# A change to a kernel

A Trainium2 kernel in raw Bass. Each change is traced through the code before it is run; then its result is given, and at the end why.

## The inputs

From the reference program:

~~~python
D_MODEL = 1024
BATCH = 1
SEQ = 256
DEPTH = 4
N_MIXERS = 3
EPS = 1e-6
D_FF = -(-8 * D_MODEL // (3 * 256)) * 256
FOURIER_GROUP = 128
N_FOURIER_GROUPS = D_MODEL // FOURIER_GROUP
S5_GROUP = 16
S5_GROUPS = D_MODEL // S5_GROUP
S5_STATE = 64
S5_DT_MIN = 1e-3
S5_DT_MAX = 1e-1
HEAD_DIM = 64
HEADS_PER_GROUP = D_MODEL // HEAD_DIM
DILATED_GROUPS = ((128, 1), (512, 4), (2048, 16))
N_ATTN_GROUPS = len(DILATED_GROUPS)
N_ATTN_HEADS = N_ATTN_GROUPS * HEADS_PER_GROUP
QKV_WIDTH = N_ATTN_GROUPS * 3 * HEADS_PER_GROUP * HEAD_DIM
ATTN_OUT = HEADS_PER_GROUP * HEAD_DIM
NUM_BUCKETS = 32
MAX_DISTANCE = 1024
N_LAYERS_A = (DEPTH + 2) // 3
N_LAYERS_B = (DEPTH + 1) // 3
N_LAYERS_C = DEPTH // 3
DEPTH_2 = 2
N_EVEN = (DEPTH_2 + 1) // 2
N_ODD = DEPTH_2 // 2
NORM_EPS = 1e-6
RG_W = D_MODEL
RG_BLOCKS = 8
RG_BLOCK_W = RG_W // RG_BLOCKS
RG_C = 8.0
CONV_WIDTH = 4
MLA_HEADS = 8
MLA_NOPE = 128
MLA_ROPE = 64
MLA_V = 128
MLA_QK = MLA_NOPE + MLA_ROPE
Q_LORA = 512
def setup_inputs(seed=0):
    out = dict(first_inputs(seed))
    for name, value in second_inputs(seed + 1).items():
        if name != "x":
            out[name + "_2"] = value
    return out
def setup_inputs(seed=0):
    import zlib
    import numpy as np
    out = dict(_drawn_inputs(seed))
    spreads = {}
    factors = {'s5_lambda_re': 200.0,
     'attn_q_gain': 4.298,
     'attn_k_gain': 4.552,
     'norm_mix_post_2': 3.776,
     'norm_ffn_pre_2': 3.037,
     'norm_ffn_post_2': 4.602,
     'rg_gate_a_b_2': 200.0,
     'rg_gate_x_b_2': 64.0,
     'mla_q_norm_2': 8.0,
     'mla_kv_norm_2': 6.646,
     'gdn_norm_2': 184.38,
     'rg_conv_b_2': 8.0}
    for name, (base, spread) in spreads.items():
        noise = np.random.default_rng([zlib.crc32(name.encode()), seed]).standard_normal(out[name].shape)
        drawn = base * np.exp(spread * noise) if base else spread * noise
        out[name] = jnp.asarray(drawn.astype(out[name].dtype))
    for name, factor in factors.items():
        out[name] = (out[name] * factor).astype(out[name].dtype)
    return out
~~~

## The kernel

This version passes the check below. Parts that the changes do not touch are left out, as marked.

~~~python
import math
from contextlib import ExitStack
import numpy as np
import concourse.bass as bass
from concourse import mybir
F32 = mybir.dt.float32
F32R = mybir.dt.float32r
I32 = mybir.dt.int32
ALU = mybir.AluOpType
ACT = mybir.ActivationFunctionType
AX = mybir.AxisListType
P = 128
T = 256
# ... lines 14 to 23 left out
ROUND = 1.5 * 2.0 ** 23
TWO_PI = 6.283185
# ... lines 26 to 62 left out
def round_item(k, act, used, i=0):
# ... lines 64 to 68 left out
    act.activation(k.hi[:, item % CUT, :], k.raw[:, item % RAW, :], ACT.Copy).then_inc(k.item_rounded, 1)
def cut_item(k, engine, used, i=0):
# ... lines 71 to 74 left out
    engine.tensor_tensor(k.lo[:, item % CUT, :], k.raw[:, item % RAW, :], k.hi[:, item % CUT, :].bitcast(F32), ALU.subtract)\
# ... lines 76 to 92 left out
class Parts:
# ... lines 94 to 105 left out
    def scalar(self, act):
        for j in range(self.kt):
# ... lines 108 to 112 left out
            else:
                act.activation(self.pair[0][:, j, :], self.full()[:, j, :], ACT.Copy).then_inc(self.k.cut_round.s, 1)
# ... lines 115 to 125 left out
    def low(self, engine, j, signal):
        engine.wait_ge(self.k.cut_round.s, self.b_r + j + 1)
        engine.tensor_tensor(self.pair[1][:, j, :], self.full()[:, j, :], self.pair[0][:, j, :].bitcast(F32), ALU.subtract)\
# ... lines 129 to 134 left out
def norm(k, src, kt, gain_col, dst, width, times=1.0, pair=None, slot=0, add_to=None, side=None):
# ... lines 136 to 138 left out
    with nc.sbuf_tensor("norm_sq" + tag, [P, kt, T], F32) as sq, nc.Block() as block:
# ... lines 140 to 143 left out
        def _(act):
# ... lines 145 to 147 left out
            act.activation(k.root[:, :], k.ps[:, 0, 0:T], ACT.Sqrt, scale=times / width,
                           bias=eps[:, 0:1]).then_inc(k.root_done.s, 1)
# ... lines 150 to 156 left out
        def _(dve):
            dve.wait_ge(k.root_done.s, b_root + 1)
            dve.reciprocal(k.rs[:, slot, :], k.root[:, :]).then_inc(k.norm_done.s, 1)
            if not pair:
                dve.wait_ge(k.norm_done.s, b_inv + 1)
                for j in range(kt):
                    dve.scalar_tensor_tensor(dst[:, j, :], src[:, j, :], k.vec[:, gain_col + j:gain_col + j + 1],
                                             k.rs[:, slot, :], ALU.mult, ALU.mult).then_inc(k.norm_out.s, 1)
                    if add_to is not None and j % 2:
                        dve.wait_ge(k.norm_out.s, b_n + j)
                        dve.tensor_tensor(add_to[:, j - 1, :], add_to[:, j - 1, :], dst[:, j - 1, :], ALU.add)
        if add_to is not None:
            @block.gpsimd
            def _(pool):
                for j in range(1, kt, 2):
                    pool.wait_ge(k.norm_out.s, b_n + j + 1)
                    pool.tensor_tensor(add_to[:, j, :], add_to[:, j, :], dst[:, j, :], ALU.add)
# ... lines 174 to 262 left out
def swiglu(k, src, out, parts):
# ... lines 264 to 274 left out
    with k.nc.sbuf_tensor(f"silu{first}", [P, 2, T], F32) as silu, k.nc.sbuf_tensor(f"hidden{first}", [P, 2, T], F32) as hidden, \
            k.nc.sbuf_tensor(f"hidden_h{first}", [P, 2, T], F32R) as hid_h, \
            k.nc.sbuf_tensor(f"hidden_l{first}", [P, 2, T], F32R) as hid_l, \
# ... lines 278 to 323 left out
        def _(dve):
            parts.vector(dve)
            def step(i, b):
# ... lines 327 to 332 left out
                dve.tensor_tensor(hid_l[:, b % 2, :], hidden[:, b % 2, :], hid_h[:, b % 2, :].bitcast(F32), ALU.subtract)\
# ... lines 334 to 351 left out
def fourier(k, first=False):
    nc = k.nc
    with nc.sbuf_tensor(f"dft_hf{k.used}", [P, 2, 2, 2 * P], F32) as hf, \
            nc.sbuf_tensor(f"dft_h{k.used}", [P, KT, T], F32R) as f_h, nc.sbuf_tensor(f"dft_l{k.used}", [P, KT, T], F32R) as f_l:
# ... lines 356 to 359 left out
        with nc.Block() as block:
# ... lines 361 to 364 left out
                def over_features(g):
                    if g >= 2:
                        pe.wait_ge(k.dft1_out.s, b_c + g - 1)
                    for a in range(2):
                        mm = pe.matmul(k.ps[:, g % 2, a * T:(a + 1) * T], k.h[:, g, a * P:(a + 1) * P], dft,
                                       start=True, stop=True)
                    mm.then_inc(k.dft1_done.s, 1)
                over_features(0)
                for g in range(KT):
                    if g + 1 < KT:
                        over_features(g + 1)
                    pe.wait_ge(k.dft1_out.s, b_c + g + 1)
                    if g >= 2:
                        pe.wait_ge(k.dft2_low.s, b_l + g - 1)
                    for a in range(2):
                        pe.matmul(k.ps[:, 2 + g % 2, 0:T], hf[:, g % 2, a, 0:P], cs[:, a, :], start=(a == 0), stop=False)
                        mm = pe.matmul(k.ps[:, 2 + g % 2, 0:T], hf[:, g % 2, a, P:2 * P], ns[:, a, :], start=False,
                                       stop=(a == 1))
                    mm.then_inc(k.dft2_done.s, 1)
            def low(dve, g):
                dve.wait_ge(k.dft2_out.s, b_o + g + 1)
                dve.tensor_tensor(f_l[:, g, :], k.ps[:, 2 + g % 2, 0:T], f_h[:, g, :].bitcast(F32), ALU.subtract)\
                   .then_inc(k.dft2_low.s, 1)
            @block.vector
            def _(dve):
                for g in range(KT):
                    dve.wait_ge(k.dft1_done.s, b_f + g + 1)
                    if g >= 2:
                        dve.wait_ge(k.dft2_done.s, b_s + g - 1)
                    dve.tensor_copy(hf[:, g % 2, :, :], k.ps[:, g % 2, :].rearrange("p (a n) -> p a n", a=2))\
                       .then_inc(k.dft1_out.s, 1)
                    if g:
                        low(dve, g - 1)
                low(dve, KT - 1)
            @block.scalar
            def _(act):
                for g in range(KT):
                    act.wait_ge(k.dft2_done.s, b_s + g + 1)
                    act.activation(f_h[:, g, :], k.ps[:, 2 + g % 2, 0:T], ACT.Copy).then_inc(k.dft2_out.s, 1)
                    if first and g < CUT:
                        round_item(k, act, START - CUT + g)
        for s in (k.dft1_done, k.dft1_out, k.dft2_done, k.dft2_out, k.dft2_low):
            s.n += KT
        linear(k, (f_h, f_l), KT, KT, dve_out=residual(k))
SG, SP_, SN = 64, 16, 64
# ... lines 410 to 416 stand in the diff
        def sb(name, shape, dt=F32):
            return ctx.enter_context(nc.sbuf_tensor(name, shape, dt))
        lam = sb("lam", [P, 3, ST])
        w = sb("s5_w", [P, 12, ST])
        dt_, r, y, th, sn, cs_, ar, ai, m2, cr, ci, t0 = (w[:, j, :] for j in range(12))
        bT = sb("s5_bT", [P, 2, 2, KT, 2, SN])
        cT = sb("s5_cT", [P, 3, ST, 2, SP_])
        yd = sb("s5_yd", [P, KT, T])
        even_odd = const(k, "b_half")
        c_half = const(k, "c_half")
        V = k.s5v
        A = k.s5a
        with nc.sbuf_tensor("s5_b_raw", [P, 2, 2, KT, SN], F32) as b_raw, \
                nc.sbuf_tensor("s5_c_raw", [P, 2, ST, SP_], F32) as c_raw:
            def side(sp):
                sp.dma_start(lam[:, :, :], k.ins["s5_lam"]).then_inc(k.side_here.s, 16)
                sp.dma_start(b_raw[:, :, :, :, :].rearrange("p a b c d -> p (a b c d)"), k.ins["s5_b"]).then_inc(k.side_here.s, 16)
                sp.dma_start(c_raw[:, :, :, :].rearrange("p a b c -> p (a b c)"), k.ins["s5_c"]).then_inc(k.side_here.s, 16)
            norm(k, k.x, KT, VEC_AT["norm_mix_g"] + KT, k.h, D, side=side)
            with nc.sbuf_tensor("s5_c_w", [P, 4, ST, SP_], F32) as c_w, nc.Block() as block:
                b0, v0, a0 = k.side_here.n, V.n, A.n
                @block.gpsimd
                def _(pool):
                    pool.wait_ge(k.side_here.s, b0 + 48)
                    for half in range(2):
                        for a in range(2):
                            pool.tensor_scalar(bT[:, a, :, :, half, :].rearrange("p a b n -> p (a b) n"),
                                               b_raw[:, a, :, :, :].rearrange("p a b n -> p (a b) n"),
                                               even_odd[:, half:half + 1], None, ALU.mult)
                @block.scalar
                def _(act):
                    act.wait_ge(k.side_here.s, b0 + 48)
                    act.activation(dt_, lam[:, 2, :], ACT.Exp).then_inc(A.s, 1)
                    act.wait_ge(V.s, v0 + 1)
                    act.activation(r, ar, ACT.Exp).then_inc(A.s, 1)
                    act.wait_ge(V.s, v0 + 4)
                    act.activation(sn, y, ACT.Sin, scale=TWO_PI).then_inc(A.s, 1)
                    act.activation(t0, y, ACT.Abs).then_inc(A.s, 1)
                    act.wait_ge(A.s, a0 + 4)
                    act.activation(cs_, t0, ACT.Sin, scale=-TWO_PI, bias=k.half_pi[:, 0:1]).then_inc(A.s, 1)
                @block.vector
                def _(dve):
                    n = [v0]
                    def tick(ins):
                        n[0] += 1
                        ins.then_inc(V.s, 1)
                        dve.wait_ge(V.s, n[0])
                    dve.wait_ge(A.s, a0 + 1)
                    tick(dve.tensor_tensor(ar, lam[:, 0, :], dt_, ALU.mult))
                    tick(dve.scalar_tensor_tensor(th, lam[:, 1, :], 1.0 / (2 * math.pi), dt_, ALU.mult, ALU.mult))
                    tick(dve.tensor_scalar(m2, th, ROUND, -ROUND, ALU.add, ALU.add))
                    tick(dve.tensor_tensor(y, th, m2, ALU.subtract))
                    dve.wait_ge(A.s, a0 + 5)
                    tick(dve.tensor_tensor(ar, r, cs_, ALU.mult))
                    tick(dve.tensor_scalar(ar, ar, -1.0, None, ALU.add))
                    tick(dve.tensor_tensor(ai, r, sn, ALU.mult))
                    tick(dve.tensor_tensor(m2, lam[:, 0, :], lam[:, 0, :], ALU.mult))
                    tick(dve.tensor_tensor(t0, lam[:, 1, :], lam[:, 1, :], ALU.mult))
                    tick(dve.tensor_tensor(m2, m2, t0, ALU.add))
                    tick(dve.reciprocal(m2, m2))
                    tick(dve.tensor_tensor(cr, ar, lam[:, 0, :], ALU.mult))
                    tick(dve.tensor_tensor(t0, ai, lam[:, 1, :], ALU.mult))
                    tick(dve.tensor_tensor(cr, cr, t0, ALU.add))
                    tick(dve.tensor_tensor(cr, cr, m2, ALU.mult))
                    tick(dve.tensor_tensor(ci, ai, lam[:, 0, :], ALU.mult))
                    tick(dve.tensor_tensor(t0, ar, lam[:, 1, :], ALU.mult))
                    tick(dve.tensor_tensor(ci, ci, t0, ALU.subtract))
                    tick(dve.tensor_tensor(ci, ci, m2, ALU.mult))
                    crb = spread(cr.rearrange("p (c o) -> p c o", o=1), 2, SP_)
                    cib = spread(ci.rearrange("p (c o) -> p c o", o=1), 2, SP_)
                    tick(dve.tensor_tensor(c_w[:, 0, :, :], c_raw[:, 0, :, :], crb, ALU.mult))
                    tick(dve.tensor_tensor(c_w[:, 1, :, :], c_raw[:, 1, :, :], cib, ALU.mult))
                    tick(dve.tensor_tensor(c_w[:, 0, :, :], c_w[:, 0, :, :], c_w[:, 1, :, :], ALU.subtract))
                    tick(dve.tensor_tensor(c_w[:, 2, :, :], c_raw[:, 0, :, :], cib, ALU.mult))
                    tick(dve.tensor_tensor(c_w[:, 3, :, :], c_raw[:, 1, :, :], crb, ALU.mult))
                    tick(dve.tensor_tensor(c_w[:, 2, :, :], c_w[:, 2, :, :], c_w[:, 3, :, :], ALU.add))
                    for half in range(2):
                        for j, (src, sign) in enumerate(((0, 1.0), (0, -1.0), (2, -1.0))):
                            tick(dve.tensor_scalar(cT[:, j, :, half, :], c_w[:, src, :, :], c_half[:, half:half + 1], sign,
                                                   ALU.mult, ALU.mult))
                    tick(dve.tensor_scalar(y[:, ST // 2:ST], y[:, ST // 2:ST], -1.0, None, ALU.mult))
                    k.s5_ticks = n[0] - v0
# ... lines 499 to 511 stand in the diff
            v1 = V.n
            def cidx(kt, j, d):
                return d * (ST // 2) + kt * 4 + j
            @block.tensor
            def _(pe):
                def drive(q):
                    kt, j, d = order[q]
                    if q >= 3:
                        pe.wait_ge(s_free.s, q - 2)
                    for a in range(2):
                        mm = pe.matmul(k.ps[:, DRIVE_BANKS[q % 3], a * T:(a + 1) * T],
                                       bT[32 * j:32 * j + 32, a, d, kt, :, :].rearrange("p a b -> p (a b)"),
                                       k.h[32 * j:32 * j + 32, kt, :], start=True, stop=True, tile_position=(32 * j, 0))
                    mm.then_inc(s_bu.s, 1)
                drive(0)
                drive(1)
                for q, (kt, j, d) in enumerate(order):
                    if q + 2 < ST:
                        drive(q + 2)
                    if j == 0 and d == 0 and kt >= 2:
                        pe.wait_ge(s_out.s, kt - 1)
                    pe.wait_ge(s_prod.s, q + 1)
                    c = cidx(kt, j, d)
                    for m, (a, b, which) in enumerate(((0, 0, 0), (1, 1, 1), (0, 1, 2), (1, 0, 2))):
                        mm = pe.matmul(k.ps[32 * j:32 * j + 32, 2 + kt % 2, 0:T],
                                       cT[:, which, c, :, :].rearrange("p a b -> p (a b)"), prod[:, q % 2, a, b, :],
                                       start=(d == 0 and m == 0), stop=(d == 1 and m == 3), tile_position=(0, 32 * j))
                    mm.then_inc(s_y.s, 1)
            @block.scalar
            def _(act):
                def phase(q):
# ... lines 543 to 550 stand in the diff
                    if q + 1 < ST:
                        phase(q + 1)
# ... lines 553 to 559 stand in the diff
                                   bias=k.half_pi[:, 0:1]).then_inc(s_tab.s, 1)
            def y_out(dve, kt):
                dve.wait_ge(s_y.s, 8 * (kt + 1))
                dve.scalar_tensor_tensor(yd[:, kt, :], k.h[:, kt, :], k.vec[:, VEC_AT["s5_d"] + kt:VEC_AT["s5_d"] + kt + 1],
# ... lines 564 to 580 stand in the diff
                    bu = k.ps[:, DRIVE_BANKS[q % 3], :].rearrange("p (a n) -> p a n", a=2)
                    dve.wait_ge(s_bu.s, q + 1)
                    dve.wait_ge(s_tab.s, q + 1)
                    dve.tensor_tensor(mod[:, :, :], bu, sinb, ALU.mult)
                    if q:
                        dve.wait_ge(s_scan.s, q)
                    dve.tensor_tensor(bm, bu, cosb, ALU.mult).then_inc(s_free.s, 1)
                    dve.wait_ge(s_free.s, q + 1)
                    dve.tensor_tensor(bm[:, 0, :], bm[:, 0, :], mod[:, 1, :], ALU.add)
                    dve.tensor_tensor(bm[:, 1, :], bm[:, 1, :], mod[:, 0, :], ALU.subtract).then_inc(s_bm.s, 1)
                    dve.wait_ge(s_bm.s, q + 1)
                    if q >= 2:
                        dve.wait_ge(s_prod.s, q - 1)
                    rb = spread(r[:, c:c + 1], 1, T)
                    for a in range(2):
                        if d == 0:
                            mm = dve.tensor_tensor_scan(g[:, s, a, :], rb, bm[:, a, :], 0.0, ALU.mult, ALU.add)
                        else:
                            mm = dve.tensor_tensor_scan(g[:, s, a, ::-1], rb, bm[:, a, ::-1], 0.0, ALU.mult, ALU.add)
                    mm.then_inc(s_scan.s, 1)
                    if j == 3 and d == 1:
                        if kt > 0:
                            y_out(dve, kt - 1)
# ... lines 604 to 611 stand in the diff
                    for a in range(2):
                        mm = pool.tensor_tensor(prod[:, s, a, :, :], spread(g[:, s, a:a + 1, :], 1, 2), tab[:, q % 3, :, :], ALU.mult)
                    mm.then_inc(s_prod.s, 1)
        parts = Parts(k, yd, k.hp, KT, gelu=True)
        with nc.sbuf_tensor([P, 2, T], F32) as sg, nc.sbuf_tensor([P, 2, T], F32) as pr:
            glu(k, k.hp, sg, pr, parts)
def spread(ap, axis, n):
    shape = list(ap.shape)
    shape[axis] = n
    return ap.broadcast_to(shape)
def glu(k, src, sg, pr, parts):
    first = k.used
    b_sig, b_out, b_mul = k.act_done.n, k.out_done.n, k.mul_done.n
    with k.nc.Block() as block:
        @block.sync
        def _(sp):
            loads(k, sp, first, 2 * KT)
        @block.tensor
        def _(pe):
            w = Weights(k, pe, first)
            for n in range(KT):
                if n >= 2:
                    pe.wait_ge(k.mul_done.s, b_mul + n - 1)
                for half in range(2):
                    for j in range(KT):
                        if n == 0 and half == 0:
                            parts.here(pe, j)
                        mm = product(pe, k.ps[:, n % 2, half * T:(half + 1) * T], w.tile((2 * n + half) * ITEM + j),
                                     pair_tile(src, j), start=(j == 0), stop=(j == KT - 1))
                    mm.then_inc(k.item_used, 1)
        block.gpsimd(parts.gpsimd)
        @block.scalar
        def _(act):
            parts.scalar(act)
            for n in range(KT):
                act.wait_ge(k.item_used, first + 2 * n + 2)
                if n >= 2:
                    act.wait_ge(k.mul_done.s, b_mul + n - 1)
                act.activation(sg[:, n % 2, :], k.ps[:, n % 2, 0:T], ACT.Sigmoid).then_inc(k.act_done.s, 1)
                for half in range(2):
                    round_item(k, act, first + 2 * n + half)
        @block.vector
        def _(dve):
            parts.vector(dve)
            for n in range(KT):
                dve.wait_ge(k.act_done.s, b_sig + n + 1)
# ... lines 658 to 660 left out
                dve.tensor_tensor(k.x[:, n, :], k.x[:, n, :], pr[:, n % 2, :], ALU.add)
# ... lines 662 to 666 left out
AH = 16
# ... lines 668 to 670 left out
def token_major(k, jobs, kt=KT):
    first = k.used
    b_out = k.out_done.n
    with k.nc.Block() as block:
# ... lines 675 to 693 left out
        def _(act):
            for n, (_, out3) in enumerate(jobs):
# ... lines 696 to 698 left out
                act.activation(out3[:, 0, 0:512], k.ps[:, n % 2 * 4, :], ACT.Copy)
                act.activation(out3[:, 0, 512:1024], k.ps[:, n % 2 * 4 + 1, :], ACT.Copy).then_inc(k.token_out.s, 1)
# ... lines 701 to 711 left out
def attention_bias(k, tab0, tab12):
    nc = k.nc
    with nc.sbuf_tensor("ab_onehot", [32, 3, 512], F32) as onehot, nc.sbuf_tensor("ab_mask", [AH, 3, 512], F32) as mask, \
            nc.sbuf_tensor("ab_rel", [32, GROUPS * AH], F32) as rel, \
            nc.sbuf_tensor("ab_tab", [AH, 3, 512], F32) as tab, nc.Block() as block:
        b_in, b_p, b_t, b_w = k.side_here.n, k.bias_ps.n, k.bias_tab.n, k.bias_written.n
        @block.sync
        def _(sp):
# ... lines 720 to 723 left out
            sp.dma_start(tab0, tab[:, 0, :]).then_inc(k.bias_written.s, 16)
            sp.dma_start(tab12, tab[:, 1:3, 0:P]).then_inc(k.bias_written.s, 16)
# ... lines 726 to 733 left out
        def _(dve):
            dve.wait_ge(k.bias_ps.s, b_p + 1)
            dve.tensor_tensor(tab[:, :, :], k.ps[0:AH, 0:3, :], mask[:, :, :], ALU.add).then_inc(k.bias_tab.s, 1)
# ... lines 737 to 740 left out
def attention(k):
    nc = k.nc
    with ExitStack() as ctx:
# ... lines 744 to 751 left out
        with nc.sbuf_tensor("at_ph", [P, KT, T], F32R) as ph, nc.sbuf_tensor("at_pl", [P, KT, T], F32R) as pl:
            sort_tokens(k, (ph, pl), falling=True)
            project_heads(k, [(ph, pl)] * GROUPS, VEC_AT["attn_q_gain"], qT, scaled=True)
            sort_tokens(k, (ph, pl), falling=False)
            srcs = [k.hp, (ph, pl), (ph, pl)]
# ... lines 757 to 763 left out
def sort_tokens(k, dst, falling):
    with k.nc.Block() as block:
# ... lines 766 to 773 left out
        def _(act):
            for j in range(KT):
                out, src = part(1, j)
                act.activation(out, src, ACT.Copy)
# ... lines 778 to 780 left out
def project_heads(k, srcs, gain_col, dst, scaled):
# ... lines 782 to 785 left out
    with nc.sbuf_tensor(f"ph_sq{first}", [P, 2, T], F32) as sq, nc.sbuf_tensor(f"ph_rt{first}", [P, 2, T], F32) as rt, \
            nc.sbuf_tensor(f"ph_inv{first}", [P, 2, T], F32) as inv, nc.Block() as block:
# ... lines 788 to 809 left out
        def _(act):
            for n in range(N):
# ... lines 812 to 818 left out
                act.activation(rt[:, n % 2, :], k.ps[:, 4 + n % 2, 0:T], ACT.Sqrt, scale=1.0 if scaled else 1.0 / 64,
                               bias=k.eps64[:, 0:1] if scaled else k.eps[:, 0:1]).then_inc(k.root_done.s, 1)
# ... lines 821 to 836 left out
def attend(k, tab0, tab12, qT, kT, v, oT):
    nc = k.nc
    HG = 2
    with ExitStack() as ctx:
# ... lines 841 to 923 left out
        def _(dve):
            def masked(q):
# ... lines 926 to 933 left out
                dve.tensor_tensor(sc[:, q % 2, 0:T], k.ps[:, SCORE_BANKS[q % 3], 0:T], bias0[:, hg % 2, hh, a, :], ALU.add)
                dve.tensor_tensor(sc[:, q % 2, T:512], k.ps[:, SCORE_BANKS[q % 3], T:512], b12, ALU.add).then_inc(s_max.s, 1)
# ... lines 936 to 952 left out
        def _(act):
            def copied(q):
# ... lines 955 to 957 left out
                act.activation(pt[:, q % 2, :], k.ps[:, 2 + q % 2, :], ACT.Copy).then_inc(s_cp.s, 1)
            for q in range(N):
# ... lines 960 to 963 left out
                act.activation(pr[:, q % 2, :], sc[:, q % 2, :], ACT.Exp, bias=st[:, q % 2, 1:2],
# ... lines 965 to 974 left out
def ffn_second(k, layer):
    parts = norm(k, k.x, KT, VEC_AT["norm_ffn_pre_2"] + KT * layer, k.h, D, pair=k.hp)
    with k.nc.sbuf_tensor(f"ffn_m{layer}", [P, KT, T], F32) as m:
# ... lines 978 to 982 left out
def hybrid(k):
    nc = k.nc
    with ExitStack() as ctx:
# ... lines 986 to 992 left out
        with nc.sbuf_tensor("rg_x", [P, KT, T + 3], F32) as xr, nc.sbuf_tensor("rg_gate", [P, KT, T], F32) as gate:
# ... lines 994 to 997 left out
            def project_out(act, n, ps):
                if n < KT:
                    return act.activation(xr[:, n, 3:3 + T], ps, ACT.Copy)
                if n < 2 * KT:
                    return act.activation(gate[:, n - KT, :], ps, ACT.Gelu_apprx_tanh)
                if n < 2 * KT + QL:
                    return act.activation(cq[:, n - 2 * KT, :], ps, ACT.Copy)
                if n < 2 * KT + QL + KVL:
                    return act.activation(ckv[:, n - 2 * KT - QL, :], ps, ACT.Copy)
                return act.activation(kpe[:, :], ps, ACT.Copy)
            with nc.sbuf_tensor("rg_xc", [P, KT, T], F32) as xc, nc.sbuf_tensor("rg_xch", [P, KT, T], F32R) as xch, \
                    nc.sbuf_tensor("rg_xcl", [P, KT, T], F32R) as xcl:
# ... lines 1010 to 1013 left out
        with nc.sbuf_tensor("hy_m", [P, KT, T], F32) as m, nc.sbuf_tensor("hy_yh", [P, 2 * KT, T], F32R) as yh, \
                nc.sbuf_tensor("hy_yl", [P, 2 * KT, T], F32R) as yl:
            linear(k, (yh, yl), 2 * KT, KT, dve_out=store_to(m), parts=(Parts(k, y, (yh, yl), 2 * KT),))
            post_norm(k, m, VEC_AT["norm_mix_post_2"])
class RgConv:
# ... lines 1019 to 1022 left out
    def beside(self, name, engine, b):
# ... lines 1024 to 1026 left out
        if name == "vector":
            engine.wait_ge(k.out_done.s, self.b_out + n + 1)
            bc = VEC_AT["rg_conv_b_2"] + n
            for j in range(4):
                wc = VEC_AT["rg_conv_w_2"] + KT * j + n
                w = k.vec[:, wc:wc + 1]
                if j == 0:
                    ins = engine.tensor_scalar(self.xc[:, n, :], self.xr[:, n, 0:T], w, k.vec[:, bc:bc + 1], ALU.mult, ALU.add)
                else:
                    engine.wait_ge(k.s5v.s, self.b_v + 3 * n + j)
                    ins = engine.scalar_tensor_tensor(self.xc[:, n, :], self.xr[:, n, j:j + T], w, self.xc[:, n, :], ALU.mult, ALU.add)
                ins.then_inc(k.s5v.s if j < 3 else k.rg_xc.s, 1)
        elif name == "scalar":
            engine.wait_ge(k.rg_xc.s, n + 1)
            engine.activation(self.xch[:, n, :], self.xc[:, n, :], ACT.Copy).then_inc(k.rg_high.s, 1)
        elif name == "gpsimd":
            engine.wait_ge(k.rg_high.s, n + 1)
            engine.tensor_tensor(self.xcl[:, n, :], self.xc[:, n, :], self.xch[:, n, :].bitcast(F32), ALU.subtract)
def rg_lru(k, xr, xc, xch, xcl, gate, y):
    nc = k.nc
    first = k.used
    V, A = k.s5v, k.s5a
    lam = VEC_AT["rg_lambda_2"]
    with ExitStack() as ctx:
# ... lines 1051 to 1081 left out
        def _(act):
            act.activation(col[:, 0, :], lcol, ACT.Abs).then_inc(A.s, 1)
            act.wait_ge(A.s, a0 + 1)
            act.activation(col[:, 1, :], col[:, 0, :], ACT.Exp, scale=-1.0).then_inc(A.s, 1)
            act.wait_ge(A.s, a0 + 2)
            act.activation(col[:, 2, :], col[:, 1, :], ACT.Ln, bias=k.one_c[:, 0:1]).then_inc(A.s, 1)
            act.wait_ge(V.s, v0 + 3)
            for n in range(KT):
                act.wait_ge(*gates_ready(n))
                ba, bx = VEC_AT["rg_gate_a_b_2"] + n, VEC_AT["rg_gate_x_b_2"] + n
                act.activation(xr[:, n, 0:T], k.ps[:, n % 4, 0:T], ACT.Sigmoid, bias=k.vec[:, ba:ba + 1])
                act.activation(y[:, KT + n, :], k.ps[:, n % 4, T:2 * T], ACT.Sigmoid, bias=k.vec[:, bx:bx + 1]).then_inc(s_sig, 1)
                act.wait_ge(s_sig, n + 1)
                act.activation(y[:, n, :], xr[:, n, 0:T], ACT.Tanh, scale=col[:, 5, n:n + 1]).then_inc(s_tanh, 1)
            for item in range(2):
                round_item(k, act, first + item)
            for n in range(KT):
                act.activation(xr[:, n, 0:T], xr[:, n, 0:T], ACT.Exp, scale=col[:, 4, n:n + 1]).then_inc(s_at, 1)
            for n in range(KT):
                act.wait_ge(s_q, n + 1)
                act.activation(y[:, n, :], y[:, n, :], ACT.Sqrt, scale=2.0).then_inc(s_root, 1)
# ... lines 1103 to 1115 left out
        def _(dve):
# ... lines 1117 to 1119 left out
            dve.tensor_tensor(col[:, 3, :], col[:, 3, :], col[:, 2, :], ALU.add).then_inc(V.s, 1)
# ... lines 1121 to 1123 left out
            for n in range(KT):
                dve.wait_ge(s_tanh, n + 1)
                dve.tensor_scalar(rc[:, n % 2, 0, :], y[:, n, :], 1.0, None, ALU.add).then_inc(V.s, 1)
# ... lines 1127 to 1130 left out
            for n in range(KT):
# ... lines 1132 to 1139 left out
                dve.tensor_tensor_scan(hs[:, n % 2, :], xr[:, n, 0:T], b1[:, n % 2, :], 0.0, ALU.mult, ALU.add).then_inc(s_h, 1)
# ... lines 1141 to 1164 left out
def rope(k, q, kpe, kr, cs):
# ... lines 1166 to 1168 left out
    V, A = k.s5v, k.s5a
    with ExitStack() as ctx:
# ... lines 1171 to 1188 left out
        def _(act):
            act.wait_ge(V.s, v0 + 7)
            act.activation(w[:, 3, :], w[:, 2, :], ACT.Abs).then_inc(A.s, 1)
            act.activation(cs[:, 1, :], w[:, 2, :], ACT.Sin).then_inc(A.s, 1)
            act.wait_ge(A.s, a0 + 1)
            act.activation(cs[:, 0, :], w[:, 3, :], ACT.Sin, scale=-1.0, bias=k.half_pi[:, 0:1]).then_inc(A.s, 1)
        @block.vector
        def _(dve):
# ... lines 1197 to 1204 left out
            tick(dve.tensor_scalar(w[:, 2, :], w[:, 1, :], 1.0 / (2 * math.pi), ROUND, ALU.mult, ALU.add))
            tick(dve.tensor_scalar(w[:, 4, :], w[:, 2, :], -ROUND, None, ALU.add))
            tick(dve.scalar_tensor_tensor(w[:, 0, :], w[:, 4, :], -C1, w[:, 1, :], ALU.mult, ALU.add))
            tick(dve.scalar_tensor_tensor(w[:, 1, :], w[:, 4, :], -C2, w[:, 0, :], ALU.mult, ALU.add))
            tick(dve.tensor_scalar(w[:, 2, :], w[:, 1, :], 3.1415925, -3.1415925, ALU.min, ALU.max))
            dve.wait_ge(A.s, a0 + 3)
            for j, (x, out) in enumerate(tiles_):
# ... lines 1212 to 1215 left out
                dve.tensor_tensor(out, pr[:, j % 2, 0, :], pr[:, j % 2, 1, :], ALU.add)
# ... lines 1217 to 1219 left out
def mla_attend(k, q, kn, kr, v, y):
    nc = k.nc
    with ExitStack() as ctx:
# ... lines 1223 to 1275 left out
        def _(dve):
            mask = const(k, "causal")
            def masked(i):
# ... lines 1279 to 1283 left out
                dve.tensor_tensor(sc[:, i % 2, 0:n], k.ps[:, SCORE_BANKS[i % 3], 0:n], mask[:, T - n:T], ALU.add).then_inc(s_["max"], 1)
# ... lines 1285 to 1304 left out
        def _(act):
            def copied(i):
# ... lines 1307 to 1310 left out
                act.activation(pt[:, i % 2, 0:n], k.ps[:, 2 + i % 2, 0:n], ACT.Copy).then_inc(s_["cp"], 1)
            for i in range(N):
# ... lines 1313 to 1317 left out
                act.activation(pr[:, i % 2, 0:n], sc[:, i % 2, 0:n], ACT.Exp, bias=st[:, i % 2, 1:2],
# ... lines 1319 to 1325 left out
def gdn(k):
    nc = k.nc
    with ExitStack() as ctx:
# ... lines 1329 to 1345 left out
        with nc.sbuf_tensor("l2_sq", [P, 2, 2 * T], F32) as sq, nc.sbuf_tensor("l2_rt", [P, 2, 2 * T], F32) as rt, \
                nc.sbuf_tensor("l2_inv", [P, 2, 2 * T], F32) as inv:
# ... lines 1348 to 1350 left out
        with nc.sbuf_tensor("gdn_m", [P, KT, T], F32) as m, nc.sbuf_tensor("gdn_vh", [P, 2 * KT, T], F32R) as vh, \
                nc.sbuf_tensor("gdn_vl", [P, 2 * KT, T], F32R) as vl:
            linear(k, (vh, vl), 2 * KT, KT, dve_out=store_to(m), parts=(Parts(k, v, (vh, vl), 2 * KT),))
            post_norm(k, m, VEC_AT["norm_mix_post_2"] + KT)
def gdn_gates(k, col, wba, par):
    nc = k.nc
    V, A = k.s5v, k.s5a
    with ExitStack() as ctx:
# ... lines 1359 to 1379 left out
        def _(act):
# ... lines 1381 to 1385 left out
            act.activation(e[:, 1, :, :, :], e[:, 0, :, :, :], ACT.Exp, scale=-1.0).then_inc(A.s, 1)
            act.wait_ge(A.s, a0 + 3)
            act.activation(e[:, 2, :, :, :], e[:, 1, :, :, :], ACT.Ln, bias=k.one_c[:, 0:1]).then_inc(A.s, 1)
# ... lines 1389 to 1394 left out
        def _(dve):
# ... lines 1396 to 1401 left out
            for a in range(2):
                tick(dve.tensor_scalar(zz[:, a, 0, :], k.ps[:, a, 0:GH], -1.0, None, ALU.mult))
                tick(dve.tensor_tensor(zz[:, a, 1, :], k.ps[:, a, GH:2 * GH], par[:, 1, :], ALU.add))
            tick(dve.tensor_scalar(e[:, 3, :, :, :], zz[:, :, :, :], 0.0, None, ALU.max))
            dve.wait_ge(A.s, a0 + 4)
            tick(dve.tensor_tensor(e[:, 0, :, :, :], e[:, 3, :, :, :], e[:, 2, :, :, :], ALU.add))
# ... lines 1408 to 1415 left out
            tick(dve.tensor_tensor(t0[:, :, 0, :], col[:, :, 5, :], col[:, :, 1, :], ALU.subtract))
            tick(dve.tensor_tensor(t0[:, :, 1, :], k.ps[:, 4:6, 0:GH], col[:, :, 1, :], ALU.add))
# ... lines 1418 to 1420 left out
def conv_silu(k, qk, v, parts):
# ... lines 1422 to 1424 left out
    with k.nc.sbuf_tensor("conv_acc", [P, 2, T], F32) as acc, k.nc.Block() as block:
# ... lines 1426 to 1441 left out
        def _(dve):
            parts.vector(dve)
            for n in range(nt):
# ... lines 1445 to 1447 left out
                for s in range(4):
# ... lines 1449 to 1452 left out
                    else:
                        ins = dve.scalar_tensor_tensor(acc[:, n % 2, s:T], k.ps[:, n % 4, 0:T - s], wc, acc[:, n % 2, s:T],
                                                       ALU.mult, ALU.add)
# ... lines 1456 to 1473 left out
class L2Norms:
# ... lines 1475 to 1501 left out
    def root(self, act, n):
# ... lines 1503 to 1507 left out
        act.activation(self.rt[:, n % 2, :], k.ps[:, 4 + n % 2, :], ACT.Sqrt, scale=float(P) if query else 1.0,
                       bias=(k.eps128 if query else k.eps)[:, 0:1]).then_inc(k.root_done.s, 1)
# ... lines 1510 to 1519 left out
def head_norms(k, o, z):
    with k.nc.sbuf_tensor("hn_sq", [P, 2, 2 * T], F32) as sq, k.nc.sbuf_tensor("hn_rt", [P, 2, 2 * GH], F32) as rt, \
            k.nc.sbuf_tensor("hn_inv", [P, 4, 2 * T], F32) as inv, k.nc.Block() as block:
# ... lines 1523 to 1544 left out
        def _(act):
# ... lines 1546 to 1550 left out
            act.activation(rt[:, 0, :], k.ps[:, 7, 0:2 * GH], ACT.Sqrt, scale=1.0 / P, bias=k.eps[:, 0:1])\
# ... lines 1552 to 1573 left out
def delta_rule(k, col, qk, v):
# ... lines 1575 to 1577 left out
    with ExitStack() as ctx:
# ... lines 1579 to 1733 left out
        def _(act):
            for hg in range(NG):
                U = 2 * hg
                for a in range(2):
                    act.wait_ge(g.t, U + a + 1)
                    for hh in range(HG):
                        h = HG * hg + hh
                        ins = act.activation(E[:, a, hh, :, :], E[:, a, hh, :, :], ACT.Exp, bias=col[:, a, 1, h:h + 1])
                    ins.then_inc(g.e, 1)
                for a in range(2):
# ... lines 1744 to 1754 left out
                    for hh in range(HG):
                        h = HG * hg + hh
                        ins = act.activation(bv[:, a, hh, :], k.ps[:, 6, hh * P:(hh + 1) * P], ACT.Copy, scale=col[:, a, 0, h:h + 1])
# ... lines 1758 to 1761 left out
                    act.activation(ktok[:, a, :, :], k.ps[:, 7, 0:2 * P].rearrange("p (h n) -> p h n", h=2), ACT.Copy).then_inc(g.kc, 1)
                for l in levels:
                    if l > 1:
                        for a in range(2):
# ... lines 1766 to 1768 left out
                            act.activation(Ps[:, a, :, :], four(a), ACT.Copy).then_inc(g.pc, 1)
                    if l in (2, 3):
# ... lines 1771 to 1773 left out
                        for hh in range(HG):
                            h = HG * hg + hh
                            ins = act.activation(kbg[:, a, hh, :], ktok[:, a, hh // 2, :], ACT.Copy, scale=col[:, a, 2, h:h + 1])
                        ins.then_inc(g.kb, 1)
                for a in range(2):
                    act.wait_ge(g.w, U + a + 1)
                    act.activation(wT[:, a, :, :], four(7), ACT.Copy).then_inc(g.wc, 1)
                for n in range(4):
                    act.wait_ge(g.o, 4 * hg + n + 1)
                    act.activation(v[:, HG * hg:HG * (hg + 1), n * GC:(n + 1) * GC],
                                   k.ps[:, 2 + n % 2, 0:HG * GC].rearrange("p (h n) -> p h n", h=HG), ACT.Copy).then_inc(g.oc, 1)
        @block.vector
        def _(dve):
            for hg in range(NG):
                U = 2 * hg
                for a in range(2):
# ... lines 1790 to 1792 left out
                    for b in range(2):
                        ins = dve.tensor_tensor(E[:, a, 2 * b:2 * b + 2, :, :].rearrange("p h c n -> p h (c n)"),
                                                k.ps[:, 2 + 2 * a + b, :].rearrange("p (h n) -> p h n", h=2),
                                                spread(dmask.rearrange("p (o n) -> p o n", o=1), 1, 2), ALU.add)
# ... lines 1797 to 1810 left out
                for l in levels:
                    for a in range(2):
                        if l == 1:
                            dve.wait_ge(g.p, 12 * hg + a + 1)
                            dve.wait_ge(g.mt, 12 * hg + a + 1)
                            dve.tensor_tensor(X[:, a, :, :], idb, four(a), ALU.subtract)
                            dve.tensor_tensor(XT[:, a, :, :], idb, MT[:, a, :, :], ALU.subtract).then_inc(g.x, 1)
                        else:
                            dve.wait_ge(g.px, 10 * hg + 2 * (l - 2) + a + 1)
                            if l < LEVELS:
                                dve.tensor_tensor(X[:, a, :, :], X[:, a, :, :], four(2 + 2 * a), ALU.subtract)
                            dve.tensor_tensor(XT[:, a, :, :], XT[:, a, :, :], four(3 + 2 * a), ALU.subtract).then_inc(g.x, 1)
# ... lines 1823 to 1825 left out
                for n in range(4):
                    a, p0 = n // 2, GC * (n % 2)
                    part = slice(p0, p0 + GC)
                    if n:
                        dve.wait_ge(g.ws, 3 * hg + n)
                        dve.tensor_tensor(u[part, a, :, :], u[part, a, :, :], four(n % 2)[part, :, :], ALU.subtract).then_inc(g.vn, 1)
                    if n < 3:
# ... lines 1833 to 1837 left out
                        else:
# ... lines 1839 to 1841 left out
                            dve.tensor_tensor(S[:, (n + 1) % 2, :, :], Sd[:, :, :], four(4 + n % 2), ALU.add).then_inc(g.s, 1)
# ... lines 1843 to 1875 left out
def build(nc, ins, x_in, out, plan, n_items):
# ... lines 1877 to 1880 left out
    with ExitStack() as ctx:
# ... lines 1882 to 1886 left out
        def counted(name, n=0):
            return Signal(sem(name), n)
        k.sem = sem
        k.ps = ctx.enter_context(nc.psum_tensor("ps", [P, 8, 512], F32))
        k.raw = sb("raw", [P, RAW, ITEM * P])
        k.hi = sb("hi", [P, CUT, ITEM * P], F32R)
        k.lo = sb("lo", [P, CUT, ITEM * P], F32R)
        k.x = sb("x", [P, KT, T])
        k.h = sb("h", [P, KT, T])
        k.hp = sb("h_high", [P, KT, T], F32R), sb("h_low", [P, KT, T], F32R)
        k.rs = sb("reciprocal_root", [P, 2, T])
        k.root = sb("root", [P, T])
        k.vec = sb("vec", [P, NVEC])
        k.consts = sb("consts", [P, ins["consts"].shape[1]])
        k.ones = sb("ones", [P, P])
        k.eps = sb("eps", [P, 1])
        k.zeros = sb("zeros", [P, 512], mybir.dt.bfloat16)
        k.item_here = [sem(f"item_here_{s}") for s in range(RAW)]
        k.item_rounded = sem("item_rounded")
        k.item_cut = sem("item_cut")
        k.item_used = sem("item_used")
        k.input_here = sem("input_here")
        k.setup_done = sem("setup_done")
        k.stored = sem("stored")
        k.sq_done = counted("squares_done")
        k.sum_done = counted("square_sum_done")
        k.root_done = counted("root_done")
        k.norm_done = counted("norm_done")
        k.act_done = counted("scalar_part_done")
        k.norm_out = counted("norm_tile")
        k.cut_round = counted("high_part")
        k.cut_low = counted("low_part")
        k.dft2_low = counted("token_dft_low_part")
        k.low_even = counted("low_part_even_tile")
        k.low_odd = counted("low_part_odd_tile")
        k.token_out = counted("token_major_first_half_out")
        k.silu_done = counted("silu_done")
        k.mul_done = counted("product_done")
        k.side_here = counted("side_inputs_here")
        k.dft1_done = counted("feature_dft_done")
        k.dft1_out = counted("feature_dft_copied")
        k.dft2_done = counted("token_dft_done")
        k.dft2_out = counted("token_dft_copied")
        k.s5v = counted("s5_vector_steps")
        k.s5a = counted("s5_scalar_steps")
        k.s5_bu = counted("s5_drive_in_psum")
        k.s5_y = counted("s5_output_terms")
        k.s5_ang = counted("s5_fraction_of_turn")
# ... lines 1935 to 1940 stand in the diff
        k.s5_prod = counted("s5_products_done")
        k.s5_out = counted("s5_output_tile")
        k.at_sc = counted("attention_scores")
        k.at_max = counted("attention_scores_masked")
        k.at_neg = counted("attention_row_maximum")
        k.at_exp = counted("attention_probabilities")
        k.at_rd = counted("attention_inverse_sum")
        k.at_diag = counted("attention_inverse_sum_diagonal")
        k.at_tr = counted("attention_probabilities_transposed")
        k.at_cp = counted("attention_transposed_copied")
        k.at_pv = counted("attention_values_mixed")
        k.at_o = counted("attention_heads_out")
        k.at_fill = counted("attention_bias_filled")
        k.at_bias = [counted("attention_bias_0"), counted("attention_bias_1")]
        k.bias_ps = counted("bias_in_psum")
        k.bias_tab = counted("bias_table")
        k.bias_written = counted("bias_written")
        k.rg_xc = counted("rg_convolved")
        k.rg_gate = counted("rg_gates_in_psum")
        k.rg_sig = counted("rg_sigmoids")
        k.rg_at = counted("rg_decay")
        k.rg_q = counted("rg_quotient")
        k.rg_root = counted("rg_root")
        k.rg_fin = counted("rg_tile_done")
        k.rg_high = counted("rg_convolved_high_part")
        k.rg_tanh = counted("rg_tanh_done")
        k.rg_quotient = counted("rg_inverse_done")
        k.rg_input = counted("rg_gated_input")
        k.rg_scanned = counted("rg_scanned")
        k.rope_sw = counted("rope_halves_swapped")
        k.rope_out = counted("rope_products")
        k.gg_ba = counted("gdn_b_a_in_psum")
        k.gg_g = counted("gdn_g_done")
        k.gg_gc = counted("gdn_cumulated")
        k.cv_silu = counted("conv_silu_done")
        k.hn_inv = counted("head_norm_inverse")
        k.hn_rows = counted("head_norm_rows")
        k.hn_pool = counted("head_norm_scaled_by_pool")
        k.eps128 = sb("eps128", [P, 1])
        k.eps192 = sb("eps192", [P, 1])
        k.one_c = sb("one_c", [P, 1])
        k.eps64 = sb("eps64", [P, 1])
        k.half_pi = sb("half_pi", [P, 1])
        k.round_c = sb("round_c", [P, 1])
        k.out_done = counted("output_done", 8)
        k.hidden_done = counted("hidden_done", 8)
        with nc.Block() as block:
# ... lines 1988 to 1996 left out
            def _(dve):
# ... lines 1998 to 2005 left out
                dve.memset(k.round_c[:, :], ROUND)
# ... lines 2007 to 2018 left out
def residual(k):
    def out(dve, n, ps):
        return dve.tensor_tensor(tile_of(k.x, n), tile_of(k.x, n), ps, ALU.add)
# ... lines 2022 to 2092 left out
def s5_lam(inp):
    def lay(a):
        return a.reshape(2, SG // 2, 2, SN).transpose(2, 3, 0, 1).reshape(P, ST)
# ... lines 2096 to 2101 left out
def s5_c(inp):
    def lay(a):
        return a[0].reshape(2, SG // 2, 2, SP_, SN).transpose(2, 4, 0, 1, 3).reshape(P, ST * SP_)
# ... lines 2105 to 2108 left out
def constants():
# ... lines 2110 to 2112 left out
    ang = 2 * np.pi * np.outer(i, i) / P
    parts["dft_feature"] = np.concatenate([np.cos(ang), np.sin(ang)], 1) / math.sqrt(T * P)
# ... lines 2115 to 2195 left out
~~~

## The check

Each version is built for the chip and then run in the instruction-level simulator with its race detector on. The run must end, and the outputs must be finite and agree with the reference within bounds. A version can fail by a data race, a semaphore race, a deadlock, NaN or inf, wrong values, a read of memory that it has not written, or a refusal by the build. The simulator fills memory that was never written with NaN and refuses most reads of bytes that still belong to an earlier tile.

## Change 1, to the kernel above

~~~diff
--- before.py
+++ after.py
@@ -410,7 +410,6 @@
 ST = 2 * SG // 2
 DRIVE_BANKS = 0, 1, 4
 TURN_BANK = 5
-ANGLE_BANKS = 6, 7
 def s5(k):
     nc = k.nc
     with ExitStack() as ctx:
@@ -499,13 +498,13 @@
                 k.side_here.n += 48
                 V.n += k.s5_ticks
                 A.n += 5
-        with nc.sbuf_tensor([P, 2, T], F32) as ph, nc.sbuf_tensor([P, 2, 3, T], F32) as ang, \
+        with nc.sbuf_tensor([P, 2, 2, T], F32) as ph, nc.sbuf_tensor([P, 2, 3, T], F32) as ang, \
                 nc.sbuf_tensor([P, 3, 2, T], F32) as tab, nc.sbuf_tensor([P, 2, T], F32) as mod, \
                 nc.sbuf_tensor([P, 2, 2, T], F32) as g, \
                 nc.sbuf_tensor([P, 2, 2, 2, T], F32) as prod, nc.Block() as block:
             order = [(kt, j, d) for kt in range(KT) for j in range(4) for d in range(2)]
             s_bu, s_y, s_ang, s_phase, s_tab = k.s5_bu, k.s5_y, k.s5_ang, k.s5_phase, k.s5_tab
-            s_abs, s_bm = k.s5_abs, k.s5_bm
+            s_abs, s_bm, s_turns = k.s5_abs, k.s5_bm, k.s5_turns
             s_free, s_scan, s_prod, s_out = k.s5_free, k.s5_scan, k.s5_prod, k.s5_out
             tvec = const(k, "time")
             bm = k.ps[:, TURN_BANK, :].rearrange("p (a n) -> p a n", a=2)
@@ -543,8 +542,11 @@
                     c = cidx(*order[q])
                     if q >= 2:
                         act.wait_ge(s_ang.s, q - 1)
-                    act.activation(ph[:, q % 2, :], tvec, ACT.Identity, scale=y[:, c:c + 1], bias=k.round_c[:, 0:1])
-                    act.activation(k.ps[:, ANGLE_BANKS[q % 2], 0:T], tvec, ACT.Copy, scale=y[:, c:c + 1]).then_inc(s_phase.s, 1)
+                    act.activation(ph[:, q % 2, 0, :], tvec, ACT.Identity, scale=y[:, c:c + 1], bias=k.round_c[:, 0:1])
+                    act.activation(ph[:, q % 2, 1, :], tvec, ACT.Copy, scale=y[:, c:c + 1]).then_inc(s_turns.s, 1)
+                    act.wait_ge(s_turns.s, q + 1)
+                    act.activation(ph[:, q % 2, 0, :], ph[:, q % 2, 0, :], ACT.Identity, scale=-1.0, bias=k.round_c[:, 0:1])\
+                       .then_inc(s_phase.s, 1)
                 act.wait_ge(V.s, v1)
                 phase(0)
                 for q in range(ST):
@@ -553,7 +555,7 @@
                     act.wait_ge(s_ang.s, q + 1)
                     if q >= 3:
                         act.wait_ge(s_prod.s, q - 2)
-                    act.activation(tab[:, q % 3, 1, :], ang[:, q % 2, 0, :], ACT.Sin, scale=-TWO_PI)
+                    act.activation(tab[:, q % 3, 1, :], ang[:, q % 2, 0, :], ACT.Sin, scale=TWO_PI)
                     act.activation(ang[:, q % 2, 1, :], ang[:, q % 2, 0, :], ACT.Abs).then_inc(s_abs.s, 1)
                     act.wait_ge(s_abs.s, q + 1)
                     act.activation(tab[:, q % 3, 0, :], ang[:, q % 2, 1, :], ACT.Sin, scale=-TWO_PI,
@@ -564,17 +566,8 @@
                                          k.ps[:, 2 + kt % 2, 0:T], ALU.mult, ALU.add).then_inc(s_out.s, 1)
             @block.vector
             def _(dve):
-                def angle(q):
-                    dve.wait_ge(s_phase.s, q + 1)
-                    if q >= 2:
-                        dve.wait_ge(s_tab.s, q - 1)
-                    dve.scalar_tensor_tensor(ang[:, q % 2, 0, :], ph[:, q % 2, :], -ROUND, k.ps[:, ANGLE_BANKS[q % 2], 0:T],
-                                             ALU.add, ALU.subtract).then_inc(s_ang.s, 1)
-                angle(0)
                 for q, (kt, j, d) in enumerate(order):
                     c = cidx(kt, j, d)
-                    if q + 1 < ST:
-                        angle(q + 1)
                     s = q % 2
                     cosb = spread(tab[:, q % 3, 0:1, :], 1, 2)
                     sinb = spread(tab[:, q % 3, 1:2, :], 1, 2)
@@ -604,8 +597,17 @@
                 y_out(dve, KT - 1)
             @block.gpsimd
             def _(pool):
+                def angle(q):
+                    pool.wait_ge(s_phase.s, q + 1)
+                    if q >= 2:
+                        pool.wait_ge(s_tab.s, q - 1)
+                    pool.tensor_tensor(ang[:, q % 2, 0, :], ph[:, q % 2, 0, :], ph[:, q % 2, 1, :], ALU.add).then_inc(s_ang.s, 1)
+                angle(0)
+                angle(1)
                 for q, (kt, j, d) in enumerate(order):
                     s = q % 2
+                    if q + 2 < ST:
+                        angle(q + 2)
                     pool.wait_ge(s_scan.s, q + 1)
                     if q >= 2:
                         pool.wait_ge(s_y.s, q - 1)
@@ -1935,6 +1937,7 @@
         k.s5_phase = counted("s5_angle_in_turns")
         k.s5_tab = counted("s5_cos_sin_done")
         k.s5_abs = counted("s5_fraction_abs")
+        k.s5_turns = counted("s5_turns")
         k.s5_free = counted("s5_drive_read")
         k.s5_bm = counted("s5_drive_turned")
         k.s5_scan = counted("s5_scans_done")
~~~

### Trace

1. The hunks in order.
 - `ANGLE_BANKS = 6, 7` goes, so the turns leave PSUM.
 - `ph` grows from `[P, 2, T]` to `[P, 2, 2, T]`.
 - The alias `s_turns` is taken from `k.s5_turns`.
 - ScalarE `phase(q)`: rounding into `ph[:, q % 2, 0, :]`, turns into `ph[:, q % 2, 1, :]`, an increment and wait on `s_turns`, then an in-place negation that increments `s_phase`.
 - The sine of `ang` takes `scale=TWO_PI`.
 - VectorE loses `angle`, with its waits on `s_phase` and `s_tab`.
 - GpSimd gains `angle`: one add into `ang[:, q % 2, 0, :]`, incrementing `s_ang`, called two trips ahead.
 - `build` gains `k.s5_turns`.

2. Space. Is the 2 KiB growth of `ph` a new peak? The loop's scope holds, in bytes per partition, `ph` 4096, `ang` 6144, `tab` 6144, `mod` 2048, `g` 4096 and `prod` 8192, which is 30720. The earlier scope at the same nesting, closed before this one, holds `b_raw` 2·2·8·64·4 = 8192, `c_raw` 2·64·16·4 = 8192 and `c_w` 4·64·16·4 = 16384, which is 32768. The setup scope already needs more above the same base, so the loop's growth stays under a peak that fitted.

3. Values. With u = t·y, the first activation leaves ROUND + round(u). The in-place one forms `-1.0 * ph + ROUND`, which is −round(u), exact because both operands are integers near 1.5·2^23. The add gives u − round(u). The old code formed (ph − ROUND) − u, which is round(u) − u, the opposite sign, with `scale=-TWO_PI`. The new sign with `scale=TWO_PI` gives the same sine. The cosine goes through `ACT.Abs`, which is indifferent to sign, and its line is unchanged. The sine argument stays within ±0.5·6.283185. The sign flip is therefore made on both sides.

4. ScalarE read after write in `phase`. Can the negation read `ph[..., 0, :]` before the rounding has landed? Only the second activation increments `s_turns`, and the negation waits for `s_turns.s >= q + 1`. There is one increment per trip: q = 0 waits for 1, q = 1 for 2, q = 63 for 64. The rounding precedes the incrementing instruction on ScalarE's queue, which the Trainium skill's PSUM page calls strict FIFO. VectorE's chain here has the same form: the write of `mod`, then `bm` with an increment of `s_free`, then a wait on `s_free` before `mod` is read. The second activation also cannot finish after `s_phase` rises, because the negation has waited for it. No stale read follows.

5. Legality. The add on GpSimd takes `ph` twice and writes `ang`, all SBUF fp32; no PSUM operand remains in it, so the ban on GpSimd touching PSUM is respected. The ScalarE forms used in `phase` are a `[P, 1]` scale with a `[P, 1]` bias, a Copy with a `[P, 1]` scale, and an immediate scale with a `[P, 1]` bias. `k.round_c` is filled by `dve.memset(k.round_c[:, :], ROUND)`. `k.s5_turns` is created in `build` beside its siblings. Whether an unseen line uses `ANGLE_BANKS` cannot be read; every printed use is removed.

6. Reuse of `ph`. Can `phase(2)` overwrite slot 0 while GpSimd still reads it? It waits for `s_ang.s >= 1`, which rises when `angle(0)` completes. `phase(3)` waits for 2 and `phase(63)` for 62, which is `angle(61)`, the last reader of slot 1. All of ScalarE's own writes to the slot come after that wait. This closes for both halves.

7. Reuse of `ang`. `angle(2)` waits for `s_tab.s >= 1`. The cosine of trip 0 raises `s_tab`, after the sine and Abs reads of slot 0. `angle(63)` waits for 62, which is trip 61 on slot 1. ScalarE reads `ang` only after `s_ang.s >= q + 1`, raised by the add for that trip. GpSimd never reads `ang`, so the lack of a barrier between its cores brings no hazard from `angle` to the product that follows. The eight cores' completion is what the semaphore reports, and the consumer waits on that semaphore.

8. Waits that left VectorE. Did a remaining read lean on the waits in the old `angle`? The reads of `tab` have their own `dve.wait_ge(s_tab.s, q + 1)`, and the drive has `s_bu.s >= q + 1`. Writing `mod` at trip q must follow the adds that read it at q − 1; `dve.wait_ge(s_bm.s, q + 1)` of trip q − 1 covers the second and queue order the first. `bm` is overwritten after `s_scan.s >= q`, and `g` after `s_prod.s >= q - 1`. Each remaining access keeps a wait of its own. ScalarE's rewrite of `tab` waits for product q − 3, which follows scan q − 3 and so VectorE's reads of that slot.

9. Deadlock, first trips. GpSimd's `angle(0)` needs `s_phase` 1. `angle(1)` needs 2, and ScalarE runs `phase(1)` before its first wait on `s_ang`. ScalarE then makes table 0. At q = 1 it runs `phase(2)`, needing `s_ang` 1, and makes table 1. GpSimd's trip 0 runs `angle(2)` with `s_tab` 1 and `s_phase` 3, both produced without product 0. Then scan 0 and product 0 proceed.

10. Deadlock, a middle trip and the end. GpSimd's trip 10 holds at `angle(12)` for `s_tab` 11 and `s_phase` 13. Table 10 needs `angle(10)`, issued in trip 8, and product 7. `phase(12)` follows table 10 and needs `angle(10)`. None of these needs product 10. Scan 10 then needs table 10, drive 10 and products through 8; product 10 needs `s_y` 9, whose matmuls need product 8. Drive 10 needs `s_free` 8, raised in VectorE's trip 7. At q = 62 and 63 no further `angle` is issued, and 64 have been made for 64 tables. Is there a cycle? Every wait points to work of an earlier trip or earlier in the chain, so there is none.

11. Semaphore discipline. `s_turns` and `s_phase` are raised by ScalarE alone, and `s_ang` by GpSimd alone, once per trip. Their totals are still 64 where they existed before. The thresholds carry no base, as `s_turns` starts at its initial 0 for this block.

12. Weighing. No certain fault was found. The riskiest new access is GpSimd's read of both halves of `ph` beside ScalarE's rewrite two trips later; `act.wait_ge(s_ang.s, q - 1)` closes it, and `pool.wait_ge(s_phase.s, q + 1)` closes the other direction. What is left is unseen lines, such as another use of the removed constant. The forecast is a pass.

Verdict before the run: it passes the check (chance of passing: 92 in 100).

### Result

The version passed the check. It also gave the right result on a Trainium2 chip.

## Why change 1 passed

A near version was refused by the build:

~~~text
ValueError: I-3686: Engine Pool is invalid for TensorScalarPtr instruction. Must be DVE. A scalar_tensor_tensor runs only on the Vector engine (DVE), and the compiler refuses the program. Use nc.vector.scalar_tensor_tensor
  line 2149, in whole_program: s5(k)
  line 595, in s5: @block.gpsimd
  line 603, in _: angle(0)
  line 601, in angle: pool.scalar_tensor_tensor(ang[:, q % 2, 0, :], ph[:, q % 2, 0, :], -ROUND, ph[:, q % 2, 1, :],
~~~

From that version to this one:

~~~diff
--- before.py
+++ after.py
@@ -505,5 +505,5 @@
             order = [(kt, j, d) for kt in range(KT) for j in range(4) for d in range(2)]
             s_bu, s_y, s_ang, s_phase, s_tab = k.s5_bu, k.s5_y, k.s5_ang, k.s5_phase, k.s5_tab
-            s_abs, s_bm = k.s5_abs, k.s5_bm
+            s_abs, s_bm, s_turns = k.s5_abs, k.s5_bm, k.s5_turns
             s_free, s_scan, s_prod, s_out = k.s5_free, k.s5_scan, k.s5_prod, k.s5_out
             tvec = const(k, "time")
@@ -544,5 +544,8 @@
                         act.wait_ge(s_ang.s, q - 1)
                     act.activation(ph[:, q % 2, 0, :], tvec, ACT.Identity, scale=y[:, c:c + 1], bias=k.round_c[:, 0:1])
-                    act.activation(ph[:, q % 2, 1, :], tvec, ACT.Copy, scale=y[:, c:c + 1]).then_inc(s_phase.s, 1)
+                    act.activation(ph[:, q % 2, 1, :], tvec, ACT.Copy, scale=y[:, c:c + 1]).then_inc(s_turns.s, 1)
+                    act.wait_ge(s_turns.s, q + 1)
+                    act.activation(ph[:, q % 2, 0, :], ph[:, q % 2, 0, :], ACT.Identity, scale=-1.0, bias=k.round_c[:, 0:1])\
+                       .then_inc(s_phase.s, 1)
                 act.wait_ge(V.s, v1)
                 phase(0)
@@ -553,5 +556,5 @@
                     if q >= 3:
                         act.wait_ge(s_prod.s, q - 2)
-                    act.activation(tab[:, q % 3, 1, :], ang[:, q % 2, 0, :], ACT.Sin, scale=-TWO_PI)
+                    act.activation(tab[:, q % 3, 1, :], ang[:, q % 2, 0, :], ACT.Sin, scale=TWO_PI)
                     act.activation(ang[:, q % 2, 1, :], ang[:, q % 2, 0, :], ACT.Abs).then_inc(s_abs.s, 1)
                     act.wait_ge(s_abs.s, q + 1)
@@ -599,6 +602,5 @@
                     if q >= 2:
                         pool.wait_ge(s_tab.s, q - 1)
-                    pool.scalar_tensor_tensor(ang[:, q % 2, 0, :], ph[:, q % 2, 0, :], -ROUND, ph[:, q % 2, 1, :],
-                                              ALU.add, ALU.subtract).then_inc(s_ang.s, 1)
+                    pool.tensor_tensor(ang[:, q % 2, 0, :], ph[:, q % 2, 0, :], ph[:, q % 2, 1, :], ALU.add).then_inc(s_ang.s, 1)
                 angle(0)
                 angle(1)
@@ -1936,4 +1938,5 @@
         k.s5_tab = counted("s5_cos_sin_done")
         k.s5_abs = counted("s5_fraction_abs")
+        k.s5_turns = counted("s5_turns")
         k.s5_free = counted("s5_drive_read")
         k.s5_bm = counted("s5_drive_turned")
~~~

The easiest place to break was the instruction chosen for the turn fraction once it moved to GpSimd. The near version issued `pool.scalar_tensor_tensor(ang[:, q % 2, 0, :], ph[:, q % 2, 0, :], -ROUND, ph[:, q % 2, 1, :],` and the build refused it: "Engine Pool is invalid for TensorScalarPtr instruction. Must be DVE." That rule comes from the message.

The passing version needs only `pool.tensor_tensor(... ALU.add)`, an instruction GpSimd already runs in this kernel for `prod`, there with `ALU.mult`. The removal of `ROUND` is done beforehand on ScalarE: `ACT.Identity, scale=-1.0, bias=k.round_c[:, 0:1]` turns ROUND + round(u) into −round(u). The add then gives u − round(u), the opposite sign to the old fraction, and `scale=TWO_PI` in the sine takes that back; the `Abs` path does not see it.

The added ScalarE instruction reads what the rounding just wrote. `act.wait_ge(s_turns.s, q + 1)`, met only by the increment on the Copy issued after the rounding, orders that read, and `s_phase` now rises after the negation. The effect of leaving out that wait, or of keeping `-TWO_PI`, is not run.

The trace in hindsight. The forecast was right. Step 3 decided the values and step 4 the new read after write. Step 5 reached the place where the near version broke, but tested the add for memory and dtype only; it did not ask whether the instruction itself exists on GpSimd, which the existing `prod` product would have shown. The recount agrees: the loop's tensors come to 30720 bytes against 32768 in the setup scope, and the wait on `s_turns` runs from 1 to 64. Steps 5 and 12 left open another use of `ANGLE_BANKS` in unprinted lines; the build settles that none was executed.

To carry over. When an elementwise step moves from VectorE to GpSimd, check that the very instruction, and not only its operands, is allowed there: `scalar_tensor_tensor` is refused on Pool, while `tensor_tensor` with `ALU.add` runs. If the work is split to suit, check the sign and the wait of the added piece.
